# A change to a kernel

A Trainium2 kernel in raw Bass. Each change is traced through the code before it is run; then its result is given, and at the end why.

## The inputs

From the reference program:

~~~python
D_MODEL = 1024
BATCH = 1
SEQ = 512
DEPTH = 2
GRID_W = 64
CTX_LEN = 256
D_MIX = D_MODEL
HEAD_DIM = 64
POOL_GROUPS = 4
POOL_WINDOWS = (2, 4, 8, 16)
POOL_DIM = D_MIX // 4
POOL_GROUP_DIM = POOL_DIM // POOL_GROUPS
NA_HEADS = (D_MIX - POOL_DIM) // 2 // HEAD_DIM
NA_DIM = NA_HEADS * HEAD_DIM
NA_KH = 8
NA_KW = 16
RET_HEADS = (D_MIX - POOL_DIM - NA_DIM) // HEAD_DIM
RET_DIM = RET_HEADS * HEAD_DIM
RET_CHUNK = 128
D_FF = 2816
CONV_W = 3
ROPE_BASE = 10000.0
ROT_QUARTER = HEAD_DIM // 4
EPS = 1e-6
NEG_INF = -1e30
IN_SIZES = (POOL_DIM, NA_DIM, NA_DIM, NA_DIM, RET_DIM, RET_DIM, RET_DIM, RET_DIM)
IN_DIM = sum(IN_SIZES)
SPLIT_POINTS = tuple(int(s) for s in np.cumsum(IN_SIZES)[:-1])
DEPTH_2 = 1
MEM_TOKENS = 256
MLA_HEADS = 8
MLA_NOPE = 64
MLA_ROPE = 32
MLA_V = 64
MLA_Q_RANK = 256
MLA_KV_RANK = 128
Q_BLOCK = 128
HY_WIDTH = D_MODEL - MLA_HEADS * MLA_V
HY_ORDER = 2
HY_DIRS = 2
HY_BANDS = 16
HY_EMB = 1 + 2 * HY_BANDS
HY_FFN = 64
HY_TARGET = 1e-2
OFF_Q = 0
def setup_inputs(seed=0):
    out = dict(first_inputs(seed))
    for name, value in second_inputs(seed + 1).items():
        if name != "x":
            out[name + "_2"] = value
    return out
def setup_inputs(seed=0):
    import zlib
    import numpy as np
    out = dict(_drawn_inputs(seed))
    spreads = {}
    factors = {'norm1_g': 3.088,
     'na_rpb': 8.0,
     'ret_gn_g': 7.065,
     'norm2_g': 2.959,
     'conv_b': 2.903,
     'q_norm_g_2': 3.444,
     'hy_freq_2': 5.769,
     'attn_out_g_2': 3.779,
     'hy_out_g_2': 3.539,
     'cross_norm_g_2': 8.0,
     'mem_norm_g_2': 8.0,
     'ffn_norm_g_2': 2.827,
     'b_route_group_2': 23.953,
     'b_route_expert_2': 14.23,
     'final_norm_g_2': 7.795}
    for name, (base, spread) in spreads.items():
        noise = np.random.default_rng([zlib.crc32(name.encode()), seed]).standard_normal(out[name].shape)
        drawn = base * np.exp(spread * noise) if base else spread * noise
        out[name] = __import__('jax').numpy.asarray(drawn.astype(out[name].dtype))
    for name, factor in factors.items():
        out[name] = (out[name] * factor).astype(out[name].dtype)
    return out
~~~

## The kernel

This version passes the check below. Parts that the changes do not touch are left out, as marked.

~~~python
import contextlib
import dataclasses
import math
import numpy as np
import concourse.bass as bass
from concourse import mybir
from concourse.alu_op_type import AluOpType as ALU
F32 = mybir.dt.float32
F32R = mybir.dt.float32r
ACT = mybir.ActivationFunctionType
AX = mybir.AxisListType.X
P = 128
D = 1024
KT = D // P
S = 512
# ... lines 16 to 26 left out
STRIP = 2048
RING = 3
MLA_HEADS = 8
# ... lines 30 to 43 left out
MQ, MKV, MKR, HY = 0, 2, 3, 4
# ... lines 45 to 75 left out
PLAN = strip_plan()
STRIPS = len(PLAN)
WIDTH = [len(rows) // P * len(cols) for _, rows, cols in PLAN]
# ... lines 79 to 84 left out
        self.at, self.n = {}, 0
    def add(self, name, count):
        self.at[name] = self.n
# ... lines 88 to 156 left out
    swap = np.zeros((P, P), f)
    for q in range(64, 96):
        first = q < 80
# ... lines 160 to 166 left out
    weight = np.where(low == 0, 1.0, 2.0) / NFFT
    cos, sin = np.cos(angle(n, low)) * weight, np.sin(angle(n, low)) * weight
# ... lines 169 to 218 left out
    for i, ((name, l), rows, cols) in enumerate(PLAN):
# ... lines 220 to 241 left out
        self.sem = nc.alloc_semaphore(name)
        self.base = self.n = 0
    def up(self, by=1):
        self.n += by
        return self.sem
    def at(self, k):
        return self.base + k
    def now(self):
        return self.base + self.n
# ... lines 251 to 253 left out
def settle(engine, instruction, signal):
    instruction.then_inc(signal.up(), 1)
    engine.wait_ge(signal.sem, signal.now())
class Unit:
    def __init__(self, need, weight, tiles, partitions, width, rows=None, first=0, onto=False, carry=False):
        self.need, self.weight, self.tiles, self.rows, self.onto, self.carry = need, weight, tiles, rows, onto, carry
        self.partitions, self.width, self.first = partitions, width, first
        self.pieces = [(a, b) for a, b in ((first, min(first + width, 512)), (512, first + width)) if a < b]
class Deferred:
    def __init__(self, b, l, which, need_ctx, squares, rstd, rooms):
        self.b, self.l, self.which = b, l, which
        self.first = 0 if need_ctx else CTX
# ... lines 266 to 289 left out
        dst = self.squares[0] if k == 0 else self.squares[1 + (k - 1) % 3]
# ... lines 291 to 331 left out
        self.done, self.ready, self.sined = b.sig("features_done"), b.sig("reduced"), b.sig("sined")
# ... lines 333 to 382 left out
        for which, root in ((1, self.rstd), (0, self.first_rstd)):
# ... lines 384 to 407 left out
        settle(dve, dve.scalar_tensor_tensor(out=self.rstd, in0=self.areas[1], scalar=1.0 / D, in1=self.rstd, op0=ALU.mult, op1=ALU.add), varied)
# ... lines 409 to 446 left out
        return act.activation(self.b.rounded(self.rooms[k][1]), value, ACT.Identity, scale=gain)
# ... lines 448 to 472 left out
def tiles_in(width, *areas):
    return [a[:, i * width:(i + 1) * width] for a in areas for i in range(a.shape[1] // width)]
# ... lines 475 to 480 left out
    def __init__(self, b, first, count, bank, partial, resident=None):
        self.b, self.first, self.count, self.partial, self.resident = b, first, count, partial, resident
        self.partial_ps = [b.bank(0, 256), b.bank(1, 256)] if resident else [bank[:, 0:256]]
        self.sums_ps = b.bank(2, 256) if resident else bank[:, 256:512]
        self.copied, self.summed = b.sig("partial_copied"), b.sig("partial_summed")
        self.ends = []
# ... lines 487 to 521 left out
        ps = self.sums_ps[:, 0:4 * self.count].rearrange("p (m s) -> p m s", s=2)
# ... lines 523 to 533 left out
class Builder:
    def __init__(self, nc, t, out):
# ... lines 536 to 538 left out
        def alloc(name, cols, twin=False):
            at = (nc.sbuf_base + 31) // 32 * 32
            area = nc.alloc_sbuf_tensor(name, [P, cols], F32)[:, :]
# ... lines 542 to 548 left out
        self.ring = alloc("ring", (RING + 2) * STRIP, twin=True)
# ... lines 550 to 555 left out
        self.work = alloc("work", 10872, twin=True)
        self.ps = nc.alloc_psum_tensor("ps", [P, 4096], F32)[:, :]
# ... lines 558 to 570 left out
        self.ahead = self.turn = 0
        self.freed_at = []
        self.ramp, self.ramp_landed = self.work[:, 9728:10370], nc.alloc_semaphore("ramp_landed")
        self.hyena_landed = nc.alloc_semaphore("hyena_landed")
        self.swap_landed = nc.alloc_semaphore("swapped_tiles_landed")
        self.landed = [nc.alloc_semaphore(f"strip_landed_{i}") for i in range(RING)]
        self.done = self.sig("product_done")
    def sig(self, name):
        if name not in self.signals:
            self.signals[name] = Signal(self.nc, name)
        return self.signals[name]
    @contextlib.contextmanager
    def stage(self):
        with self.nc.Block(no_gpsimd_drain=True) as block:
            yield block
        for s in self.signals.values():
            s.close()
# ... lines 588 to 590 left out
    def bank(self, b, width=512, rows=P, first=0):
        return self.ps[first:first + rows, b * 512:b * 512 + width]
    def load_strips(self, sp, most=RING):
        until = min(len(self.freed_at) + most, STRIPS)
        for i in range(self.issued, until):
            if i >= RING:
                sp.wait_ge(self.done.sem, self.freed_at[i - RING])
            slot = i % RING
            sp.dma_start(self.ring[:, slot * STRIP:slot * STRIP + WIDTH[i]],
                         self.t["stream"][i, :, 0:WIDTH[i]]).then_inc(self.landed[slot], 16)
        self.issued = until
# ... lines 602 to 605 left out
    def rounded(self, area):
        return self.twins[area.tensor.name][:, area.offset:area.offset + area.shape[1]]
    def split_high(self, act, value, high):
        return act.activation(self.rounded(high), value, ACT.Copy)
    def high_of(self, n):
        return self.high[(n + self.turn) % 2][:, 0:WIDTH[n]]
# ... lines 612 to 616 left out
        self.ahead = count
# ... lines 618 to 633 left out
    def split_low(self, dve, value, high):
        return dve.tensor_tensor(self.rounded(value), value, self.rounded(high).bitcast(F32), ALU.subtract)
    def strips_freed(self, count):
        self.freed_at += [self.done.now()] * count
    def load(self, items):
        landed = self.sig("inputs_landed")
        with self.stage() as block:
            @block.scalar
            def _(act):
                for dst, src in items:
                    act.dma_start(dst, src).then_inc(landed.up(16), 16)
                act.wait_ge(landed.sem, landed.now())
        done, taken = self.done, self.sig("taken_by_vector")
    def project(self, units, strips, finish, sources, banks_each=1, prefetch=None, deferred=None, add=None, gpsimd=None,
                early=None, following_strip=False, loads=None, following_halves=False, after=None, beside=None, tiles_ahead=0):
        first = len(self.freed_at)
        done, taken = self.done, self.sig("taken_by_vector")
# ... lines 651 to 653 left out
        ahead, self.ahead = self.ahead, 0
        last_unit = {s: i for i, u in enumerate(units) for s in u.need}
        ends, evicted = [], []
# ... lines 657 to 660 left out
        def place(i):
            a = (i % slots) * banks_each * 512 + units[i].first
            return self.ps[0:units[i].partitions, a:a + units[i].width]
# ... lines 664 to 720 left out
            def _(sp):
                if loads:
                    loads(sp)
                self.load_strips(sp)
                if prefetch:
                    prefetch(sp)
# ... lines 727 to 775 left out
        self.ahead = int(following_strip)
    def attention(self, heads, nq, width, depth, q, k, v, outs, scale, tmp, modulation=None, prefetch=None, ahead=0, normed_pairs=None, paired=None,
# ... lines 778 to 780 left out
        exped, normed, turned = self.sig("exponentials"), self.sig("normalised"), self.sig("turned")
        copied, valued, stored = self.sig("turned_copied"), self.sig("valued"), self.sig("stored")
# ... lines 783 to 785 left out
        at = 4 * width
# ... lines 787 to 789 left out
        units = heads * nq
# ... lines 791 to 797 left out
        next_high = self.sig("next_high")
# ... lines 799 to 801 left out
        with self.stage() as block:
            @block.tensor
            def _(pe):
# ... lines 805 to 824 left out
                def values(h):
# ... lines 826 to 830 left out
                    for n in range(n_out):
# ... lines 832 to 834 left out
                        dst = outs(h)[n]
                        r0, rows = dst.base_partition(), dst.shape[0]
# ... lines 837 to 865 left out
            def _(sp):
                if prefetch:
                    prefetch(sp)
                self.load_strips(sp)
            @block.vector
            def _(dve):
# ... lines 872 to 882 left out
                def store(h):
# ... lines 884 to 888 left out
                    for n in range(n_out):
                        m = h * n_out + n
                        dve.wait_ge(valued.sem, valued.at(m + 1))
                        dst = outs(h)[n]
                        r0, rows = dst.base_partition(), dst.shape[0]
# ... lines 894 to 953 left out
    def start(self):
        landed, done = self.sig("inputs_landed"), self.sig("conditioned")
# ... lines 956 to 959 left out
            def _(sp):
                for i, (area, strip_landed) in enumerate(self.first_modulation):
                    sp.dma_start(area, self.t["first_modulation"][i]).then_inc(strip_landed, 16)
                self.load_strips(sp, 1)
                sp.dma_start(self.h, self.t["tokens"]).then_inc(self.sig("tokens_landed").up(16), 16)
                self.load_strips(sp)
            @block.scalar
            def _(act):
                for dst, src in ((self.vec, self.t["vectors"]), (self.base, self.t["base"])):
                    act.dma_start(dst, src).then_inc(landed.up(16), 16)
                act.wait_ge(landed.sem, landed.now())
                act.wait_ge(zeroed.sem, zeroed.at(1))
                act.activation(self.cond_kept, self.v("c", 0, 16).rearrange("p (k s) -> p k s", s=2), ACT.Silu)
                act.activation(self.cond[:, :, 0:2], self.v("c", 0, 16).rearrange("p (k s) -> p k s", s=2), ACT.Silu).then_inc(done.up(), 1)
                act.wait_ge(done.sem, done.now())
            @block.vector
            def _(dve):
                dve.memset(self.cond, 0.0).then_inc(zeroed.up(), 1)
    def modulation(self):
        work = ModulationProducts(self, 0, MOD_FIRST, self.bank(0), tiles_in(256, self.work[:, 0:512]), self.first_modulation)
# ... lines 980 to 982 left out
            def _(pe):
                for n in range(MOD_FIRST):
                    work.products(pe, n)
                work.sum(pe, MOD_FIRST - 1)
            @block.scalar
            def _(act):
                for n in range(MOD_FIRST):
                    work.copy(act, n)
                self.high_ahead(act, views)
                act.wait_ge(self.sig("tokens_landed").sem, 16)
            @block.vector
            def _(dve):
                self.low_ahead(dve, views)
                work.finish(dve)
    def input_projection(self, l, need_ctx):
# ... lines 998 to 1003 left out
        units = [Unit([m // 2], halves(m), range(KT), P, T + 2 if whole[m] else S + 2, first=0 if whole[m] else CTX) for m in range(NPX)]
        bias = self.small[:, 0:2 * NPX].rearrange("p (m s) -> p m s", s=2)
        def finish(dve, m, ps):
# ... lines 1007 to 1017 left out
        self.project(units, 12, finish, banks_each=2, sources=rooms, deferred=deferred, add=add)
    def pooling(self, l, need_ctx):
# ... lines 1020 to 1023 left out
        self.rope_table, table_landed = self.high[1][:, 0:1024], self.sig("table_landed")
        values = self.xn[:, 0:15 * 384].rearrange("p (n c) -> p n c", n=15)
        self.va, self.vr = values[:, 0:9, :], values[:, 9:15, :]
        turned, copied = self.sig("turned"), self.sig("turned_copied")
# ... lines 1028 to 1033 left out
        landed = self.sig("inputs_landed")
        step, ready = [self.sig("pool_step"), self.sig("vector_step")], [self.sig("pooled_0"), self.sig("pooled_1")]
        done = self.sig("product_done")
        def windows(eng, n):
# ... lines 1038 to 1042 left out
            for level in range(2 + 2 * n):
                dst = buf[n][(level + 1) % 4]
# ... lines 1045 to 1054 left out
            for a, b, o in runs:
                eng.tensor_tensor(buf[n][4][:, a:b], buf[n][4][:, a:b], px[:, n, a:b], ALU.subtract).then_inc(ready[n].up(), 1)
        with self.stage() as block:
            @block.sync
            def _(sp):
                sp.dma_start(inv, self.t["pool"].rearrange("p (n t) -> p n t", n=2)).then_inc(landed.up(16), 16)
                sp.dma_start(self.rope_table, self.t["rope"]).then_inc(table_landed.up(16), 16)
                sp.wait_ge(table_landed.sem, table_landed.now())
                sp.wait_ge(turned.sem, turned.at(15))
                for b in range(8):
                    to, of = slice(16 * b, 16 * b + 16), slice(16 * (b ^ 1), 16 * (b ^ 1) + 16)
                    sp.dma_start(px[to, NAV:NAV + 6, 0:S], px[of, RQ:RQ + 6, 0:S]).then_inc(self.swap_landed, 16)
            @block.scalar
            def _(act):
                for i in range(3):
                    act.activation(px[:, GATE + i, 0:gate_width], px[:, GATE + i, 0:gate_width], ACT.Silu)
                for n in range(15):
                    act.wait_ge(turned.sem, turned.at(n + 1))
                    act.activation(values[:, n, :], self.bank(4 + n % 4, 384), ACT.Copy).then_inc(copied.up(), 1)
            @block.gpsimd
            def _(pool):
                pool.wait_ge(landed.sem, landed.at(16))
                windows(pool, 0)
            @block.vector
            def _(dve):
                dve.tensor_tensor(centring, self.ident, self.group, ALU.subtract).then_inc(centred.up(), 1)
                dve.wait_ge(landed.sem, landed.at(16))
                windows(dve, 1)
                for n in range(2):
                    dve.wait_ge(done.sem, done.at(n + 1))
                    for a, b, o in runs:
                        dve.tensor_scalar(px[:, n, a:b], self.ps[:, n * 1024 + a:n * 1024 + b], self.v(("pool_scale", l), n), None, ALU.mult)
            @block.tensor
            def _(pe):
                for n, (tile, a) in enumerate(value_tiles):
                    if n >= 4:
                        pe.wait_ge(copied.sem, copied.at(n - 3))
# ... lines 1092 to 1097 left out
                            mm = pe.matmul(self.bank(4 + n % 4)[:, p * P:(p + 1) * P], px[:, tile + p, a:a + P], centring, start=True, stop=True)
                    mm.then_inc(turned.up(), 1)
                for n in range(2):
                    pe.wait_ge(ready[n].sem, ready[n].at(len(runs)))
                    for half in range(2):
                        r = slice(64 * half, 64 * half + 64)
                        for a, b, o in runs:
                            mm = pe.matmul(self.ps[r, n * 1024 + a:n * 1024 + b], self.v(("pool_w", l), 64 * n, 64)[r, :],
                                           buf[n][4][r, a:b], start=True, stop=True)
                    mm.then_inc(done.up(), 1)
    def _rotate(self, tiles, rows, table, tmp):
        r = slice(0, rows)
        cos, sin, swap = table[:, 0:S], table[:, S:2 * S], table[:, 2 * S:2 * S + P]
        done, turned, cosined = self.sig("product_done"), self.sig("sines_taken"), self.sig("cosines_taken")
        with self.stage() as block:
            @block.tensor
            def _(pe):
                for i, t in enumerate(tiles):
                    if i >= 8:
                        pe.wait_ge(turned.sem, turned.at(i - 7))
                    pe.matmul(self.ps[r, i % 8 * 512:i % 8 * 512 + S], swap[r, r], t, start=True, stop=True).then_inc(done.up(), 1)
            @block.gpsimd
            def _(pool):
                for i, t in enumerate(tiles):
                    pool.wait_ge(done.sem, done.at(i + 1))
                    pool.tensor_tensor(t, t, cos[r, :], ALU.mult).then_inc(cosined.up(), 1)
            @block.vector
            def _(dve):
                for i, t in enumerate(tiles):
                    dve.wait_ge(done.sem, done.at(i + 1))
                    settle(dve, dve.tensor_tensor(tmp[i % 2][r, :], self.ps[r, i % 8 * 512:i % 8 * 512 + S], sin[r, :], ALU.mult), turned)
                    dve.wait_ge(cosined.sem, cosined.at(i + 1))
                    dve.tensor_tensor(t, t, tmp[i % 2][r, :], ALU.add)
    def neighbourhood(self, l):
        px, va = self.px, self.va
        w = self.work
        first, end = (MOD_FIRST, MOD_CONTEXT) if l == 0 else (MOD_SECOND, MOD_STRIPS)
        modulation = ModulationProducts(self, first, end - first, self.bank(7), tiles_in(256, w[:, 9216:9728]))
        conditioned = self.sig("conditioned")
        scored, tk = self.sig("scored"), self.sig("max_taken")
        exped, inverted, normed = self.sig("exponentials"), self.sig("sums_inverted"), self.sig("normalised")
        turned, copied, valued, stored = self.sig("turned"), self.sig("turned_copied"), self.sig("valued"), self.sig("stored")
        vstep, zeroed = self.sig("vector_step"), self.sig("zeroed")
        units, ahead = 12, 4
        bias_in = [self.sig(f"bias_landed_{i}") for i in range(ahead)]
        pbuf = [a.rearrange("p (e k) -> p e k", e=2) for a in tiles_in(1024, w[:, 0:3072], self.high[0][:, 0:1024])]
        cos, sin = self.rope_table[:, 0:S], self.rope_table[:, S:2 * S]
        rotated = self.sig("rotated")
        pt = w[:, 3072:5120].rearrange("p (u e t q) -> p u e t q", u=2, e=2, t=4)
        gt = w[:, 5120:9216].rearrange("p (u e k) -> p u e k", u=ahead, e=2)
        stat = self.small[:, 0:24].rearrange("p (u a e) -> p u a e", u=4, a=3)
        half = [slice(0, 64), slice(64, 128)]
# ... lines 1150 to 1152 left out
        local = [[va[:, first], va[:, first + 2]] for first in WINDOW]
        share = [range(u * modulation.count // units, (u + 1) * modulation.count // units) if modulation else () for u in range(units)]
        with self.stage() as block:
            @block.tensor
            def _(pe):
                def scores(u):
# ... lines 1159 to 1162 left out
                    for out, first in ((slice(0, 256), a), (slice(256, 512), S)):
# ... lines 1164 to 1167 left out
                def turn(u):
                    for e in range(2):
                        pe.wait_ge(normed.sem, normed.at(2 * u + e + 1))
                        if u >= 1:
                            pe.wait_ge(copied.sem, copied.at(2 * u + e - 1))
                        for t in range(4):
                            mm = pe.transpose(tps[e][:, t * P:(t + 1) * P], pbuf[u % 4][:, e, t * P:(t + 1) * P], self.ident)
                        mm.then_inc(turned.up(), 1)
                def values(u):
                    p, i = divmod(u, 4)
                    pe.wait_ge(copied.sem, copied.at(2 * u + 2))
# ... lines 1179 to 1204 left out
            def _(sp):
                if l == DEPTH - 1:
                    self.load_ramp(sp)
                self.load_strips(sp)
            @block.gpsimd
            def _(pool):
                pool.memset(gt[:, :, :, 256:512], 0.0).then_inc(zeroed.up(), 1)
                for u in range(units):
                    pool.wait_ge(inverted.sem, inverted.at(u + 1))
                    for e in range(2):
                        pool.tensor_scalar(pbuf[u % 4][:, e, :], pbuf[u % 4][:, e, :], stat[:, u % 4, 2, e:e + 1], None, ALU.mult).then_inc(normed.up(), 1)
            @block.vector
            def _(dve):
                def top(u):
                    dve.wait_ge(scored.sem, scored.at(u + 1))
                    dve.wait_ge(bias_in[u % ahead].sem, bias_in[u % ahead].at(16 * (u // ahead + 1)))
# ... lines 1221 to 1293 left out
    def context_attention(self):
        px, va = self.px, self.va
        def rows(h):
# ... lines 1297 to 1308 left out
    def retention(self, l, need_ctx):
        px, vr = self.px, self.vr
        w = self.work
        at = [0]
# ... lines 1313 to 1318 left out
        table = self.ramp
# ... lines 1320 to 1323 left out
        at[0] = 1560
# ... lines 1325 to 1333 left out
        landed, vstep = self.sig("inputs_landed"), self.sig("vector_step")
        powered, masked, scored = self.sig("powered"), self.sig("masked"), self.sig("scored")
        turned, decayed, updated = self.sig("turned"), self.sig("keys_decayed"), self.sig("state_updates")
# ... lines 1337 to 1559 left out
    def output_projection(self, src, segments, residual, prefetch=None, add=None, gpsimd=None, next_sources=None, tiles_ahead=0, rooms=None):
        width = segments[-1][1]
        units = [Unit([m // 2], halves(m), range(KT), P, width) for m in range(KT)]
        next_high, after = self.sig("next_high"), None
# ... lines 1564 to 1570 left out
        def finish(eng, i, ps):
            for a, b, gate in segments:
                if gate is None:
                    ins = eng.tensor_tensor(residual(i)[:, a:b], ps[:, a:b], residual(i)[:, a:b], ALU.add)
                else:
                    ins = eng.scalar_tensor_tensor(out=residual(i)[:, a:b], in0=ps[:, a:b], scalar=gate(i), in1=residual(i)[:, a:b],
                                                   op0=ALU.mult, op1=ALU.add)
            return ins
        self.project(units, 4, finish, banks_each=2, prefetch=prefetch, add=add, gpsimd=gpsimd, after=after,
                     following_strip=bool(next_sources), following_halves=bool(next_sources), tiles_ahead=tiles_ahead,
                     sources=[(src(k)[:, 0:width], room) for k, room in zip(range(KT), rooms or tiles_in(width, self.work))])
# ... lines 1582 to 1595 left out
        ahead, self.ahead = self.ahead, 0
# ... lines 1597 to 1603 left out
        done, evicted, shifted, convolved = self.sig("product_done"), self.sig("scaled"), self.sig("shifted"), self.sig("convolved")
# ... lines 1605 to 1607 left out
        low_x, high_x = ([self.rounded(s[part]) for s in deferred.rooms] for part in (0, 1))
        tiled = lambda a: a.rearrange("p (k c) -> p k c", k=KT)
        high_w = [tiled(self.rounded(self.high[0][:, c * 1024:(c + 1) * 1024])) for c in range(2)]
        first = len(self.freed_at)
# ... lines 1612 to 1620 left out
        next_high = self.sig("next_high")
# ... lines 1622 to 1627 left out
            def _(pool):
                pool.memset(w[:, 0:4 * 772], 0.0).then_inc(zeroed.up(), 1)
# ... lines 1630 to 1651 left out
            def _(sp):
                self.load_strips(sp)
# ... lines 1654 to 1743 left out
    def ffn_down(self, l, need_ctx):
        width = T if need_ctx else S
        g, segments = self.g, self.gates(l, 5, need_ctx)
        units = [Unit([2 * m, 2 * m + 1], lambda w, j: w[j // 11].rearrange("p (k c) -> p k c", k=FT // 2)[:, j % 11, :], range(FT), P, width)
                 for m in range(KT)]
        def finish(eng, i, ps):
            for a, b, gate in segments:
                ins = eng.scalar_tensor_tensor(out=self.h[:, i, a:b], in0=ps[:, a:b], scalar=gate(i), in1=self.h[:, i, a:b],
                                               op0=ALU.mult, op1=ALU.add)
            return ins
        last = l == DEPTH - 1
        sources, tiles_ahead = self.down_sources(l, width)
# ... lines 1756 to 1779 left out
        settle(eng, eng.scalar_tensor_tensor(out=arg, in0=k, scalar=-two_pi_hi, in1=arg, op0=ALU.mult, op1=ALU.add), vstep)
        settle(eng, eng.scalar_tensor_tensor(out=arg, in0=k, scalar=-two_pi_lo, in1=arg, op0=ALU.mult, op1=ALU.add), vstep)
# ... lines 1782 to 1785 left out
        for dst, src in ((w[:, 10240:10240 + S + 5], self.t["hyena"]), (w[0:65, 6144:8192], self.t["filter"]), (w[:, 8192:10240], self.t["decay"]),
                         (w[:, 0:6144], self.t["dft"])):
            sp.dma_start(dst, src).then_inc(self.hyena_landed, 16)
    def hyena_filters(self):
# ... lines 1790 to 1795 left out
        norm, next_high = self.pair_norm, self.sig("next_high")
        h = self.features
        ex = [self.xn[:, 1536 + i * S:1536 + (i + 1) * S] for i in range(2)]
        done, vstep = self.sig("product_done"), self.sig("vector_step")
# ... lines 1800 to 1891 left out
    def second_projection(self):
        p2, norm = self.bigs(0, 16, S), self.pair_norm
# ... lines 1894 to 1899 left out
        def finish(eng, i, ps):
            n = 96 if i == MKR else P
            return eng.tensor_tensor(p2[0:n, i, :], ps, norm.rstd[0:n, :], ALU.mult)
# ... lines 1903 to 1910 left out
    def hyena(self):
        p2, u = self.p2, self.xns(4, 3 * S)
# ... lines 1913 to 1916 left out
        done, vstep, conv, turned = self.sig("product_done"), self.sig("vector_step"), self.sig("convolved"), self.sig("turned")
        copied, centre, skip_in = self.sig("copied"), self.sig("centred"), self.sig("inputs_landed")
# ... lines 1919 to 1924 left out
            def _(sp):
                sp.dma_start(skip, self.t["skip"]).then_inc(skip_in.up(16), 16)
                sp.wait_ge(skip_in.sem, skip_in.at(16))
# ... lines 1928 to 1978 left out
        tmp = [self.work[:, 6144 + i * S:6144 + (i + 1) * S] for i in range(4)]
# ... lines 1980 to 1982 left out
        with self.stage() as block:
            @block.tensor
            def _(pe):
                for o in range(2):
                    for m in range(4):
                        for half in range(2):
# ... lines 1989 to 1993 left out
                            mm.then_inc(done.up(), 1)
# ... lines 1995 to 2004 left out
            def _(act):
                for n, tiles in enumerate(latent):
                    act.activation(latent_rstd[n], latent_rstd[n], ACT.Exp, scale=-0.5)
                    for m in tiles:
                        gain = self.v("q_g", m - MQ) if m != MKV else self.v("kv_g")
                        act.activation(p2[:, m, :], p2[:, m, :], ACT.Identity, scale=gain).then_inc(gained.up(), 1)
                for k in range(KT):
                    act.activation(self.x[:, k, :], self.x[:, k, :], ACT.Identity, scale=self.v("final_g", k)).then_inc(gained.up(), 1)
# ... lines 2013 to 2024 left out
            def _(dve):
# ... lines 2026 to 2030 left out
                for o in range(2):
                    sp = self.spectra[:, o]
                    for m in range(4):
                        dve.wait_ge(done.sem, done.at(8 * o + 2 * m + 2))
                        re, im = self.bank(2 * m), self.bank(2 * m + 1)
                        kc, ks, kd = sp[:, m, :], sp[:, 4 + m, :], sp[:, 8 if m == 0 else m, :]
                        a, b = tmp[2 * (m % 2)], tmp[2 * (m % 2) + 1]
# ... lines 2038 to 2043 left out
                    for j in range(2):
# ... lines 2045 to 2049 left out
                        dve.wait_ge(vstep.sem, vstep.now() - 1)
                        dve.tensor_tensor(kept[j], kept[j], other, ALU.add).then_inc(vstep.up(), 1)
                        dve.wait_ge(vstep.sem, vstep.now() - 1)
                        dve.tensor_tensor(kept[j + 2], kept[j + 2], other, ALU.subtract).then_inc(vstep.up(), 1)
                        for t in (j, j + 2):
                            dve.wait_ge(vstep.sem, vstep.now() - (t == j))
                            dve.tensor_tensor(z[t], kept[t], u[:, t, o * S:(o + 1) * S], ALU.mult).then_inc(gated.up(), 1)
                    if o == 0:
                        dve.wait_ge(gated.sem, gated.at(4))
                        fold()
        self.mix = self.bigs(8192, 8, S)
# ... lines 2061 to 2073 stand in the diff
                dve.wait_ge(rooted.sem, rooted.at(1))
                settle(dve, dve.reciprocal(rs, rs), vstep)
                for t in range(4):
                    dve.tensor_scalar(z[t], z[t], rs[:, t:t + 1], None, ALU.mult).then_inc(normed.up(), 1)
                self.low_ahead(dve, views)
                for i in range(4):
                    dve.wait_ge(turned.sem, turned.at(i + 1))
                    dve.tensor_scalar(self.mix[:, 4 + i, 0:256], self.bank(i)[:, 0:256], self.v("hyout_g", i), None, ALU.mult)
                    dve.tensor_scalar(self.mix[:, 4 + i, 256:512], self.bank(i)[:, 256:512][:, ::-1], self.v("hyout_g", i), None, ALU.mult)
            @block.tensor
            def _(pe):
                pe.wait_ge(normed.sem, normed.at(4))
                for i in range(4):
# ... lines 2087 to 2124 stand in the diff
            MLA_HEADS, 4, S, 1,
            q=lambda h, i: [q[0:96, h, i * P:(i + 1) * P]],
            k=lambda h: [[(0, S, kk[0:96, h, :])]],
            v=lambda h, j, n: v[:, j, h * 64:(h + 1) * 64],
            outs=lambda h: [mix[rows(h), h // 2, :]],
            scale=96 ** -0.5, tmp=self.work, prefetch=self.load_memory, ahead=2,
            paired=Paired(lambda p: mix[:, p, :], tiles_in(2048, self.big[:, 2048:6144])),
            next_tiles=[(10 + 4 * i, 1, mix[:, 4 + i, :], room) for i, room in enumerate(self.hyena_high())],
            normed_pairs=NormedPairs(lambda p: mix[:, p, :], tiles_in(S, self.work[:, 6144:7168]), self.work[:, 7168:7680]))
    def hyena_high(self):
        return tiles_in(S, self.work[:, 8448:10496])
    def load_memory(self, sp):
        self.memory, self.memory_landed = self.bigs(0, KT, 256), self.nc.alloc_semaphore("memory_landed")
        sp.dma_start(self.memory, self.t["memory"]).then_inc(self.memory_landed, 16)
    def mixed_projection(self):
        mix, w = self.mix, self.work
        half_strip = lambda m: lambda s, j: s[0].rearrange("p (k c) -> p k c", k=4)[:, j, m % 4 * P:(m % 4 + 1) * P]
        units = [Unit([m // 4], half_strip(m), range(4), P, S, carry=True) for m in range(KT)]
        units += [Unit([2 + m // 4], half_strip(m), range(4, 8), P, S, onto=True) for m in range(KT)]
        rooms = list(zip([mix[:, k, :] for k in (4, 5, 6, 7, 0, 1, 2, 3)], self.hyena_high() + tiles_in(S, w[:, 0:4 * S])))
        next_high = self.sig("next_high")
        self.stream_squares, self.memory_squares = w[:, 7680:8192], w[:, 8192:8448]
        passing, memory_passing = tiles_in(S, w[:, 4096:5632]), tiles_in(256, w[:, 5632:6400])
        squared, added = self.sig("squared"), self.sig("squares_added")
        def finish(eng, i, ps):
            x = self.x[:, i - KT, :]
            return eng.tensor_tensor(x, ps, x, ALU.add)
        def square(act, i):
# ... lines 2153 to 2155 left out
            src, total, passes = (self.memory, self.memory_squares, memory_passing) if i < KT else (self.x, self.stream_squares, passing)
            if m >= 4:
                act.wait_ge(added.sem, added.at(i // KT * 7 + m - 3))
            act.activation(total if m == 0 else passes[(m - 1) % 3], src[:, m, :], ACT.Square).then_inc(squared.up(), 1)
            if i < KT:
                memory_norm.high(act, i).then_inc(next_high.up(), 1)
        def after(dve, i):
            if i < KT:
                dve.wait_ge(next_high.sem, next_high.at(i + 1))
                memory_norm.low(dve, i)
        def add_squares(pool):
            for i in range(2 * KT):
                m = i % KT
                total, passes = (self.memory_squares, memory_passing) if i < KT else (self.stream_squares, passing)
# ... lines 2170 to 2180 left out
    def memory_attention(self):
# ... lines 2182 to 2184 left out
        units, dst = [], []
# ... lines 2186 to 2196 left out
        def finish(dve, i, ps):
            if KT <= i < 2 * KT:
                return dve.tensor_scalar(dst[i], ps, token_rstd[:, i % 2:i % 2 + 1], None, ALU.mult)
            return dve.tensor_tensor(dst[i], ps, memory_rstd if i < KT else stream_rstd, ALU.mult)
# ... lines 2201 to 2215 left out
        squared, added, landed = self.sig("squared"), self.sig("squares_added"), self.sig("inputs_landed")
        def prefetch(sp):
# ... lines 2218 to 2232 left out
    def route(self):
        w, x = self.route_weights, self.x
        tokens = self.work[:, 0:4 * D].rearrange("p (t c) -> p t c", t=4)
        tmp = self.work[:, 4 * D:7168]
# ... lines 2237 to 2244 left out
        e_in, one_1, one_2, rest, weight = take(4, 8), take(4, 8), take(4, 8), take(4, 8), take(4, 8)
        self.comb, chosen_1, chosen_2, chosen, ranked_at = take(4, 32), take(4, 32), take(4, 32), take(4, 32), take(4, 32)
        comb = self.comb
        top, total, v1, v2, p1, p2, m, rstd = (take(4) for _ in range(8))
# ... lines 2249 to 2257 left out
        done, vstep, exped, ready = self.sig("product_done"), self.sig("vector_step"), self.sig("exponentials"), self.sig("argued")
        turned, token_copied, stored = self.sig("turned"), self.sig("gated"), self.sig("outputs_stored")
# ... lines 2260 to 2387 left out
            def _(pool):
                pool.wait_ge(stored.sem, stored.at(16))
                pool.wait_ge(slotted.sem, slotted.at(1))
                self.sparse.gather(pool, 0)
                self.sparse.gather(pool, 1)
            @block.sync
            def _(sp):
                self.sparse.load_beside_routing(sp)
# ... lines 2396 to 2401 left out
            def _(sp):
                with sp.If(flag(sp) == 0):
                    sparse.sync(sp)
                with sp.Else():
                    dense.sync(sp)
            @block.tensor
            def _(pe):
                with pe.If(flag(pe) == 0):
                    sparse.tensor(pe)
                with pe.Else():
                    dense.tensor(pe)
            @block.scalar
            def _(act):
                with act.If(flag(act) == 0):
                    sparse.scalar(act)
                with act.Else():
                    dense.scalar(act)
            @block.vector
            def _(dve):
                with dve.If(flag(dve) == 0):
                    sparse.vector(dve)
                with dve.Else():
                    dense.vector(dve)
            @block.gpsimd
            def _(pool):
                with pool.If(flag(pool) == 0):
                    sparse.gpsimd(pool)
                with pool.Else():
                    dense.gpsimd(pool)
    def finish(self):
        rows = self.big[:, 8192:16384].rearrange("p (e t c) -> p e t c", e=2, t=4)
# ... lines 2433 to 2436 left out
        turned, summed, squared, rooted = self.sig("turned"), self.sig("summed"), self.sig("squared"), self.sig("rooted")
# ... lines 2438 to 2454 left out
            def _(pool):
                for t in range(4):
                    pool.wait_ge(self.sparse.shares_landed[t], 16)
                    pool.tensor_tensor(rows[:, 0, t, :], rows[:, 0, t, :], rows[:, 1, t, :], ALU.add).then_inc(paired.up(), 1)
# ... lines 2459 to 2477 left out
            def _(act):
                act.activation(self.small[:, 124:125], self.ones[:, 0:1], ACT.Sqrt)
                for t in range(4):
                    act.wait_ge(summed.sem, summed.at(t + 1))
                    settle(act, act.activation(sq[t % 2], y[:, t, :], ACT.Square, accum_out=ss[:, t:t + 1]), squared)
                    act.activation(rs[:, t:t + 1], ss[:, t:t + 1], ACT.Sqrt, scale=1.0 / D, bias=EPS).then_inc(rooted.up(), 1)
            @block.sync
            def _(sp):
                for t in range(4):
                    sp.wait_ge(ready.sem, ready.at(t + 1))
                    sp.dma_start(self.out[t * P:(t + 1) * P, :], y[:, t, :]).then_inc(stored.up(16), 16)
                sp.wait_ge(stored.sem, stored.at(64))
# ... lines 2490 to 2509 left out
class DenseExperts:
    turns = EXPERTS // 2
    def __init__(self, b):
# ... lines 2513 to 2525 left out
        (self.summed, self.rooted, self.inverted, self.normed, self.comb_turned, self.comb_copied, self.comb_stored) = (
            nc.alloc_semaphore("dense_" + n) for n in ("summed", "rooted", "inverted", "normed", "combine_turned", "combine_copied", "combine_stored"))
        (self.up_done, self.silued, self.hidden_done, self.down_done, self.added, self.weighed) = (
            nc.alloc_semaphore("dense_" + n) for n in ("up_done", "silu_done", "hidden_done", "down_done", "added", "silu_weighed"))
# ... lines 2530 to 2632 left out
class SparseExperts:
    pairs = EXPERTS // 2
    def __init__(self, b):
# ... lines 2636 to 2650 left out
        self.stored = [nc.alloc_semaphore(f"rows_stored_{i}") for i in range(2)]
# ... lines 2652 to 2788 left out
~~~

## The check

Each version is built for the chip and then run in the instruction-level simulator with its race detector on. The run must end, and the outputs must be finite and agree with the reference within bounds. A version can fail by a data race, a semaphore race, a deadlock, NaN or inf, wrong values, a read of memory that it has not written, or a refusal by the build. The simulator fills memory that was never written with NaN and refuses most reads of bytes that still belong to an earlier tile.

## Change 1, to the kernel above

~~~diff
--- before.py
+++ after.py
@@ -2061,13 +2061,27 @@
         squared, rooted, normed = self.sig("squared"), self.sig("rooted"), self.sig("normalised")
         ss, rs = self.small[:, 0:4], self.small[:, 4:8]
         views = self.split_ahead(2)
+        next_high, table_landed = self.sig("next_high"), self.sig("table_landed")
+        self.latent_high = tiles_in(S, self.work[:, 0:3 * S])
+        self.latent_table = self.work[:, 8192:9344]
         with self.stage() as block:
+            @block.sync
+            def _(sp):
+                sp.dma_start(self.latent_table, self.t["rope96"]).then_inc(table_landed.up(16), 16)
+                sp.wait_ge(table_landed.sem, table_landed.at(16))
+            @block.gpsimd
+            def _(pool):
+                for i, m in enumerate((MQ, MQ + 1, MKV)):
+                    pool.wait_ge(next_high.sem, next_high.at(i + 1))
+                    self.split_low(pool, p2[:, m, :], self.latent_high[i])
             @block.scalar
             def _(act):
                 for t in range(4):
                     act.activation(tmp[t], z[t], ACT.Square, accum_out=ss[:, t:t + 1]).then_inc(squared.up(), 1)
                 act.wait_ge(squared.sem, squared.at(4))
                 act.activation(rs, ss, ACT.Sqrt, scale=1.0 / S, bias=EPS).then_inc(rooted.up(), 1)
+                for i, m in enumerate((MQ, MQ + 1, MKV)):
+                    self.split_high(act, p2[:, m, :], self.latent_high[i]).then_inc(next_high.up(), 1)
                 self.high_ahead(act, views)
             @block.vector
             def _(dve):
@@ -2087,38 +2101,92 @@
                     for t in range(4):
                         mm = pe.transpose(self.bank(i)[:, t * P:(t + 1) * P], z[t][:, i * P:(i + 1) * P], self.ident)
                     mm.then_inc(turned.up(), 1)
+    def latent_queries_and_keys(self, q, kk, v):
+        p2, table = self.p2, self.latent_table
+        r = slice(0, 96)
+        cos, sin, exchange = table[:, 0:S], table[:, S:2 * S], table[:, 2 * S:2 * S + P]
+        sines = [self.work[r, 3 * S + i * S:3 * S + (i + 1) * S] for i in range(2)]
+        first, self.ahead = len(self.freed_at), 0
+        high_w = [self.rounded(self.high_of(first + s)) for s in range(2)]
+        low_w = [self.rounded(self.ring[:, (first + s) % RING * STRIP:(first + s) % RING * STRIP + WIDTH[first + s]]) for s in range(2)]
+        high_x = [self.rounded(a) for a in self.latent_high]
+        low_x = [self.rounded(p2[:, m, :]) for m in (MQ, MQ + 1, MKV)]
+        passes = [(high_w, low_x), (high_w, high_x), (low_w, high_x)]
+        units = [(kind, h) for h in range(MLA_HEADS) for kind in "qk"] + [("v", t) for t in range(4)]
+        dst = {"q": lambda h: q[r, h, :], "k": lambda h: kk[0:64, h, :], "v": lambda t: v[:, t, :]}
+        turned_tiles = [p2[r, MKR, :]] + [q[r, h, :] for h in range(MLA_HEADS)]
+        done, copied, exchanged = self.done, self.sig("copied"), self.sig("rows_exchanged")
+        sines_taken, cosines_taken, rotated = self.sig("sines_taken"), self.sig("cosines_taken"), self.sig("rotated")
+        ends = []
+        def place(n):
+            return self.bank(n % 5)[0:{"q": 96, "k": 64, "v": P}[units[n][0]], :]
+        with self.stage() as block:
+            @block.tensor
+            def _(pe):
+                def product(n):
+                    kind, h = units[n]
+                    if n >= 5:
+                        pe.wait_ge(copied.sem, copied.at(n - 4))
+                    for i, (w, x) in enumerate(passes):
+                        if kind == "q":
+                            for j in range(2):
+                                weight = w[0].rearrange("p (k c) -> p k c", k=2)[:, j, h * 96:(h + 1) * 96]
+                                mm = pe.matmul(place(n), weight, x[j], start=i == 0 and j == 0, stop=i == 2 and j == 1)
+                        elif kind == "k":
+                            mm = pe.matmul(place(n), w[1][:, h * 64:(h + 1) * 64], x[2], start=i == 0, stop=i == 2)
+                        else:
+                            mm = pe.matmul(place(n), x[2][:, h * P:(h + 1) * P], w[1][:, 512:1024], start=i == 0, stop=i == 2)
+                    mm.then_inc(done.up(), 1)
+                    ends.append(done.now())
+                def exchange_rows(s):
+                    if s >= 1:
+                        pe.wait_ge(copied.sem, copied.at(2 * s - 1))
+                    if s >= 3:
+                        pe.wait_ge(sines_taken.sem, sines_taken.at(s - 2))
+                    pe.matmul(self.bank(5 + s % 3)[r, :], exchange[r, r], turned_tiles[s], start=True, stop=True).then_inc(exchanged.up(), 1)
+                exchange_rows(0)
+                for h in range(MLA_HEADS):
+                    product(2 * h)
+                    if h == MLA_HEADS - 1:
+                        self.strips_freed(1)
+                    product(2 * h + 1)
+                    if h >= 1:
+                        exchange_rows(h)
+                product(16)
+                exchange_rows(MLA_HEADS)
+                for n in range(17, 20):
+                    product(n)
+                self.strips_freed(1)
+            @block.sync
+            def _(sp):
+                self.load_strips(sp)
+            @block.scalar
+            def _(act):
+                for n, (kind, h) in enumerate(units):
+                    act.wait_ge(done.sem, ends[n])
+                    act.activation(dst[kind](h), place(n), ACT.Copy).then_inc(copied.up(), 1)
+                    if n >= 12:
+                        if n == 12:
+                            act.wait_ge(rotated.sem, rotated.at(1))
+                        act.activation(kk[64:96, n - 12, :], p2[64:96, MKR, :], ACT.Copy)
+            @block.gpsimd
+            def _(pool):
+                for s, tile in enumerate(turned_tiles):
+                    pool.wait_ge(exchanged.sem, exchanged.at(s + 1))
+                    pool.tensor_tensor(tile, tile, cos[r, :], ALU.mult).then_inc(cosines_taken.up(), 1)
+            @block.vector
+            def _(dve):
+                for s, tile in enumerate(turned_tiles):
+                    dve.wait_ge(exchanged.sem, exchanged.at(s + 1))
+                    settle(dve, dve.tensor_tensor(sines[s % 2], self.bank(5 + s % 3)[r, :], sin[r, :], ALU.mult), sines_taken)
+                    dve.wait_ge(cosines_taken.sem, cosines_taken.at(s + 1))
+                    dve.tensor_tensor(tile, tile, sines[s % 2], ALU.add).then_inc(rotated.up(), 1)
     def latent_attention(self):
-        p2, mix = self.p2, self.mix
-        table, landed = self.work[:, 8192:9344], self.sig("inputs_landed")
-        def load_table(sp):
-            sp.dma_start(table, self.t["rope96"]).then_inc(landed.up(16), 16)
-            sp.wait_ge(landed.sem, landed.at(16))
+        mix = self.mix
         q = self.bigs(12288, MLA_HEADS, S)
         kk = self.xns(MLA_HEADS, S)
         v = self.xns(4, S, 4096)
-        units, dst = [], []
-        for h in range(MLA_HEADS):
-            units.append(Unit([0], lambda w, j, h=h: w[0].rearrange("p (k c) -> p k c", k=2)[:, j, h * 96:(h + 1) * 96], [0, 1], 96, S))
-            dst.append(q[0:96, h, :])
-        for h in range(MLA_HEADS):
-            units.append(Unit([1], lambda w, j, h=h: w[0][:, h * 64:(h + 1) * 64], [2], 64, S))
-            dst.append(kk[0:64, h, :])
-        for t in range(4):
-            units.append(Unit([1], lambda w, j: w[0][:, 512:1024], [2], P, S, slice(t * P, (t + 1) * P)))
-            dst.append(v[:, t, :])
-        def finish(eng, i, ps):
-            if eng is self.nc.scalar:
-                return eng.activation(dst[i], ps, ACT.Copy)
-            return eng.tensor_copy(dst[i], ps)
-        self.project(units, 2, finish, prefetch=load_table,
-                     sources=[(p2[:, m, :], self.work[:, i * S:(i + 1) * S]) for i, m in enumerate((MQ, MQ + 1, MKV))])
-        tmp = [self.work[:, i * S:(i + 1) * S] for i in range(2)]
-        self._rotate([q[0:96, h, :] for h in range(MLA_HEADS)] + [p2[0:96, MKR, :]], 96, table, tmp)
-        with self.stage() as block:
-            @block.vector
-            def _(dve):
-                for h in range(MLA_HEADS):
-                    dve.tensor_copy(kk[64:96, h, :], p2[64:96, MKR, :])
+        self.latent_queries_and_keys(q, kk, v)
         def rows(h):
             return slice(64 * (h % 2), 64 * (h % 2) + 64)
         self.attention(
~~~

### Trace

1. The diff, hunk by hunk.
   - Output-gain stage, sync: a DMA of `rope96` into `work[:, 8192:9344]`, signal `table_landed`.
   - Same stage, gpsimd: three `split_low` calls in place on `p2` tiles MQ, MQ+1 and MKV, waiting on `next_high`.
   - Same stage, scalar: three `split_high` calls into the rounded view of `work[:, 0:1536]`, raising `next_high`.
   - New `latent_queries_and_keys`: 20 product units on banks 0–4, nine row exchanges on banks 5–7, `sines` in `work[0:96, 1536:2560]`, signals `done`, `copied`, `rows_exchanged`, `sines_taken`, `cosines_taken`, `rotated`.
   - `latent_attention`: the `project` call, the `_rotate` call and the vector copy stage are removed.

2. Table DMA. `table_landed.up(16)` is followed by a wait for `at(16)`, which is base+16, so the full increment is awaited inside the stage. Sync then reaches the stage end with the bytes landed. The squares use `tmp`, `work[:, 6144:8192]`, which ends where the table starts. The line defining `z` is left out, so its overlap with `work` cannot be tested and counts neither way.

3. High splits. Are the three waits right? Scalar raises `next_high` once per split, to 1, 2, 3. Pool waits for `at(1)`, `at(2)`, `at(3)` before it overwrites the matching `p2` tile, so scalar's read comes before the overwrite. Both operands and the result are in SBUF, as GpSimd needs. The bodies of `high_ahead` and `low_ahead` are left out; the three increments precede `high_ahead` on scalar, so pool's counts hold anyway.

4. Who orders the low splits before their readers? Pool's added line is `self.split_low(pool, p2[:, m, :], self.latent_high[i])`. `split_low` returns the instruction and nothing is chained to it: there is no `then_inc` and no `settle`. The first reader is PE in the following stage, through `low_x = [self.rounded(p2[:, m, :]) ...]`. The first pass is `(high_w, low_x)`, so `product(0)` reads MQ and MQ+1 at once. For n=0 the guard `if n >= 5` skips its wait, and `exchange_rows(0)` waits on nothing either. The only thing left is the stage boundary, `with self.nc.Block(no_gpsimd_drain=True) as block`.

5. Does that boundary finish pool's work? The argument names the omission of the gpsimd drain. The Trainium skill's PSUM page says that a sequencer-only increment can fire while an earlier engine instruction is still in flight, and that a standalone barrier belongs on a drain. Its GPSIMD page says completion gates whatever waits on the instruction's own semaphore. Without a drain on pool, an arrival at the barrier shows dispatch of the third `split_low`, not its landing. Printed pool writes consumed elsewhere carry increments: `ready[n].up()` on the final write of each windowed area, `cosined.up()` in `_rotate`, `normed.up()` in `neighbourhood`, `paired.up()` in `finish`. The three new writes do not. Could a chain inside the stage cover them? Vector and PE wait on `rooted`, `normed` and `turned`, none raised by pool. The access stays unordered on the printed lines; the builder's exact boundary code is not printed.

6. Strips. `split_ahead(2)` prepares two strips, and the new method takes `first` and `first+1` from `high_of` for the high part and from the ring for the low part. Widths: strip 0 is 2·768 = 1536, cut as k=2 by 8 heads of 96; strip 1 is 8·64 + 512 = 1024. After `product(14)`, the last q unit, `strips_freed(1)` records `done` at base+15; after unit 19 it records base+20. `load_strips` is traced later and waits for these values before refilling the slots. Closed by `sp.wait_ge(self.done.sem, self.freed_at[i - RING])`.

7. Products. Unit 0 uses bank 0; unit 5 reuses it after `copied.at(1)`; unit 12 uses bank 2 after `copied.at(8)`, when unit 7 has been copied; unit 19 uses bank 4 after `copied.at(15)`. `ends` is filled in order 0..19 by the tensor function, defined before scalar's. A q unit makes six matmuls, start on the first and stop on the sixth; k and v make three. Scalar reads a bank only after `ends[n]`.

8. Exchanges. s=0 is the MKR tile on bank 5. s=1 reads `q[0:96, 0, :]` after `copied.at(1)`, written by unit 0. s=4 waits for `copied.at(7)`, unit 6, and `sines_taken.at(2)`, the earlier use of bank 6. s=8 waits for `copied.at(15)` and `sines_taken.at(6)`, bank 7. Pool multiplies only after `exchanged`, so PE has read the tile; vector adds only after `cosines_taken`. `sines[0]` is rewritten at s=2, after the `settle` at s=1; VectorE is a strict FIFO and that settled instruction follows the s=0 add. These pool writes are signalled and awaited.

9. Key tail. Scalar at n=12 waits for `rotated.at(1)`, the MKR add, then copies to heads 0..7 for n=12..19, on partitions 64–95, apart from the k rows 0–63. The wait cannot hang: s=0 depends on nothing from units 12 on. `exchange_rows(8)` needs unit 14 copied, and scalar gets there without any later PE work.

10. Weighing. Banks, counts, strips and rotation close with named waits. What stays open is `split_low` on pool: an unsignalled write of the low `p2` tiles in one stage, read by PE at the start of the next, across a boundary that asks for no gpsimd drain. That is a write and a read with nothing printed to order them. The forecast is a data race on the low latent tiles; the reservation is that the boundary might wait for pool in some other way.

Verdict before the run: it fails with a data race (chance of passing: 40 in 100).

### Result

The version failed with a data race.

~~~text
RaceCondition: Single-core race (core 0)
READ(big_rounded_50) without proper synchronization with prior op WRITE(big_rounded_50) which is Pool instruction #112, but this READ is only synchronized with Pool instructions through #111.
Prior Instruction I-17631 :  PL TensorTensor wait:S[next_high]>=32 out=[dt.float32r@big_rounded_50_set:[[17664, 128], [1, 512]]] in=[dt.float32@big_set:[[17664, 128], [1, 512]], dt.float32@work_rounded_52_set:[[10872, 128], [1, 512]]] op=AluOpType.subtract 
Current Instruction I-17718 :  PE Matmult out=[dt.float32@ps_set:[[4096, 96], [1, 512]]] in=[dt.float32r@big_rounded_50_set:[[17664, 128], [1, 512]], dt.float32r@ring_rounded_51_set+8192:[[10240, 128], [1, 96]]] start_tensor_calc=True stop_tensor_calc=False tile_size=(128, 128) tile_position=(0, 0) 
~~~

## Trying a fix

Steps 4 and 5 found it: Pool #112 (I-17631) is the first `split_low`, PE I-17718 the first matmul of `product(0)`, synchronised only through #111. Each of the three pool splits needs a completion increment and a wait on pool before the undrained boundary.

~~~diff
--- before.py
+++ after.py
@@ -2074,5 +2074,5 @@
                 for i, m in enumerate((MQ, MQ + 1, MKV)):
                     pool.wait_ge(next_high.sem, next_high.at(i + 1))
-                    self.split_low(pool, p2[:, m, :], self.latent_high[i])
+                    settle(pool, self.split_low(pool, p2[:, m, :], self.latent_high[i]), self.sig("cosines_taken"))
             @block.scalar
             def _(act):
~~~

Pool now passes the boundary only after all three low splits have completed, so every PE read in the next stage follows them. `cosines_taken` is idle in this stage and raised only by pool in the next one; its waits there use `at(s + 1)` on the new base, likely advanced by `close`. The other new pool writes are already awaited by vector. The remaining risk is a second fault, hidden so far, such as an overlap in `work` or wrong values. Chance of passing: 84 in 100.

The patched version passed the check.

The run confirms that the unsettled splits were the race; the patched version was not run on a chip. The patch cures it, keeps the whole change, and gives up Pool's freedom to start a split, or to pass the boundary, before its previous split completes. "needs" is too strong: one wait on Pool for the third count, or a PE wait in the next stage, would order the same read. That `close` advances the base was a guess at left-out lines.

## Why change 1 failed

The rule is the Trainium skill's: completion is reported by a semaphore attached to the instruction, while a sequencer-only increment can fire with work in flight. Before the change, `project` made these splits, likely ordered before its matmuls by its own signals; its body is left out. A chip could be harmed too: the split writes in place, so a PE read that comes before it finds the whole value where the low part should stand. That is not run.

The trace in hindsight. Steps 4 and 5 decided it. Step 5's reservation, "the builder's exact boundary code is not printed", is settled by the message: the boundary did not order PE behind the first split. Steps 2 and 3 left `z` and the bodies of `high_ahead` and `low_ahead` open; the patched version keeps the stage's other lines and passes, so the check finds no harm in them.

To carry over. When work moves onto Pool in a stage built with `no_gpsimd_drain=True`, check that each Pool write read in a later stage is covered by an explicit drain on Pool before the stage ends, or by a completion increment, its own or that of a later Pool instruction, that is awaited before the stage ends or before the reader.
